# A change to a kernel

A Trainium2 kernel in raw Bass. Each change is traced through the code before it is run; then its result is given, and at the end why.

## The inputs

From the reference program:

~~~python
D_MODEL = 1024
BATCH = 1
SEQ = 128
DEPTH = 2
DEC_BATCH = 1
DEC_SEQ = 512
PAST_LEN = 128
GRID_W = 64
Q_BLOCK = 128
ROPE_BASE = 10000.0
NORM_EPS = 1e-6
HA = 4
DA = 64
HB = 4
NOPE = 64
ROPE_B = 32
VB = 128
Q_LORA = 192
KV_LORA = 128
HC = 8
NC = 64
W_LORA = 64
A_LORA = 64
G_LORA = 128
WKV_LN_EPS = 64e-5
WKV_DECAY_SCALE = 0.606531
HD = 8
PD = 64
G_SSM = 2
NS = 64
CHUNK = 128
D_INNER = HD * PD
CONV_CH = D_INNER + 2 * G_SSM * NS
F_FF = 2816
A_COLS = 3 * HA * 2 * DA
B_COLS = Q_LORA + KV_LORA + ROPE_B
C_COLS = 3 * HC * NC + 2 * W_LORA + 2 * A_LORA + G_LORA
D_COLS = D_INNER + CONV_CH + HD
MIX_WIDTH = HA * 2 * DA + HB * VB
kernel_name = 'hybrid_diffusion_trunk_step'
~~~

The reference program's inputs, by name, type and shape:

~~~text
x_prompt: float32 [1, 128, 1024]
x_sample: float32 [1, 512, 1024]
cache_l0_k: float32 [1, 4, 128, 128]
cache_l0_v: float32 [1, 4, 128, 128]
cache_l0_ckv: float32 [1, 128, 128]
cache_l0_kpe: float32 [1, 128, 32]
state_l1_wkv_fwd: float32 [1, 8, 64, 64]
state_l1_wkv_bwd: float32 [1, 8, 64, 64]
state_l1_ssm_fwd: float32 [1, 8, 64, 64]
state_l1_ssm_bwd: float32 [1, 8, 64, 64]
c: float32 [1, 1024]
c_ctx: float32 [1024]
ada_w_0: float32 [1024, 6144]
ada_b_0: float32 [6144]
norm1_0: float32 [1024]
norm2_0: float32 [1024]
ffn_up_0: float32 [1024, 5632]
ffn_conv_w_0: float32 [3, 5632]
ffn_conv_b_0: float32 [5632]
ffn_down_0: float32 [2816, 1024]
l0_w_in: float32 [1024, 1888]
l0_lambda_q1: float32 [64]
l0_lambda_k1: float32 [64]
l0_lambda_q2: float32 [64]
l0_lambda_k2: float32 [64]
l0_subln: float32 [128]
l0_q_norm: float32 [192]
l0_w_uq: float32 [192, 384]
l0_kv_norm: float32 [128]
l0_w_ukv: float32 [128, 768]
l0_w_out: float32 [1024, 1024]
ada_w_1: float32 [1024, 6144]
ada_b_1: float32 [6144]
norm1_1: float32 [1024]
norm2_1: float32 [1024]
ffn_up_1: float32 [1024, 5632]
ffn_conv_w_1: float32 [3, 5632]
ffn_conv_b_1: float32 [5632]
ffn_down_1: float32 [2816, 1024]
l1_w_in: float32 [1024, 3208]
l1_mu: float32 [1920]
l1_w0: float32 [2, 512]
l1_w2: float32 [2, 64, 512]
l1_a0: float32 [2, 512]
l1_a2: float32 [2, 64, 512]
l1_g2: float32 [128, 512]
l1_k_k: float32 [512]
l1_k_a: float32 [512]
l1_r_k: float32 [8, 64]
l1_ln_w: float32 [512]
l1_ln_b: float32 [512]
l1_conv_w: float32 [3, 768]
l1_conv_b: float32 [768]
l1_A_log: float32 [2, 8]
l1_dt_bias: float32 [2, 8]
l1_D: float32 [2, 8]
l1_gnorm: float32 [512]
l1_w_out: float32 [1024, 1024]
norm_f: float32 [1024]
~~~

## The kernel

This version passes the check below. Parts that the changes do not touch are left out, as marked.

~~~python
import math
from contextlib import ExitStack
import numpy as np
import concourse.bass as bass
from concourse import mybir
F32 = mybir.dt.float32
F32R = mybir.dt.float32r
ALU = mybir.AluOpType
ACT = mybir.ActivationFunctionType
AXX = mybir.AxisListType.X
P = 128
D = 1024
KT = D // P
NL, NP_, NPAST = 512, 128, 128
NT = NL + NP_
NK = NT + NPAST
FF = 2816
FT = FF // P
# ... lines 19 to 21 left out
QK = NOPE + ROPE
# ... lines 23 to 28 left out
RING = 2
BATCH = (24 - ADA_FIRST) // 2
COND0 = 2 * (BATCH - 1)
SLOT = 4096
SEG = ((0, NL), (NL, NT))
HALF = ((0, NT // 2), (NT // 2, NT))
DT_ROWS = ((0, 0), (8, 0), (16, 0), (32, 1), (40, 1), (48, 1), (64, 0), (96, 1))
def param_columns():
    at, n = {}, 0
# ... lines 38 to 44 left out
        at[name] = n
# ... lines 46 to 48 left out
    at, n = {}, 0
# ... lines 50 to 52 left out
        at[name] = (n, w)
        n += w
    return at, n
def build(nc, t_in, t_out):
# ... lines 57 to 59 left out
    with ctx:
        def sb(name, n, dt=F32):
            return ctx.enter_context(nc.sbuf_tensor(name, [P, n], dt))
        def sem(name):
            return ctx.enter_context(nc.semaphore(name))
        ps_all = ctx.enter_context(nc.psum_tensor("ps", [P, 8 * 512], F32))
        def bank(b, n=512, p0=0, p1=P):
            return ps_all[p0:p1, 512 * b:512 * b + n]
# ... lines 68 to 71 left out
        def rounded(name, over, at, n):
            return nc.alloc_sbuf_tensor_at(name, [P, n], F32R, offset=place[over] + 4 * at)
        ring = placed("ring", RING * SLOT)
# ... lines 75 to 79 left out
        ones = sb("ones", P)
        ident = sb("ident", P)
        blk = sb("blk", P)
        stat = placed("stat", 2 * NT)
        sqb = sb("sqb", 2 * NT)
        small = sb("small", 160)
        cond_b = sb("cond", COND0 + 32 * KT)
        WN = 30528
        work = placed("work", WN)
# ... lines 89 to 99 left out
        def tile(buf, t, a=0, b=NT, n=NT):
            return buf[:, t * n + a:t * n + b]
        h = lambda t, a=0, b=NT: tile(h_b, t, a, b)
        hn = lambda t, a=0, b=NT: tile(hn_b, t, a, b)
        merged = lambda t, a=0, b=NT: tile(merged_b, t, a, b)
        def pc(name, i=0, w=1, p0=0, p1=P):
            return par[p0:p1, PC[name] + i:PC[name] + i + w]
        blocks = []
# ... lines 108 to 136 left out
        full = [sem(f"block_loaded{i}") for i in range(RING)]
        parts_before = [[0] * (len(blocks) + 1) for _ in range(RING)]
        for n, (_, parts) in enumerate(blocks):
            for i in range(RING):
                parts_before[i][n + 1] = parts_before[i][n] + (len(parts) if n % RING == i else 0)
        released = []
        used = [0]
        def next_block(pe):
            n = used[0]
            used[0] += 1
            _, parts = blocks[n]
            pe.wait_ge(full[n % RING], 16 * parts_before[n % RING][n + 1])
            kt, width = parts[0][1], parts[0][4]
            return ring[:, (n % RING) * SLOT:(n % RING) * SLOT + kt * width].rearrange("p (k c) -> p k c", k=kt)
        S = {}
        def sg(name):
            if name not in S:
                S[name] = sem(name)
            return S[name]
        phase = sem("phase_left")
        phase_no = [0, 0, 0, 0]
        def leave_phase(eng, who):
            phase_no[who] += 1
            eng.drain().then_inc(phase, 1)
            eng.wait_ge(phase, 4 * phase_no[who])
        PE_, ACT_, DVE_, POOL_ = range(4)
# ... lines 163 to 169 left out
        def mm(pe, out, lhsT, rhs, first=True, last=True):
            return pe.matmul(out, lhsT, rhs, start=first, stop=last)
# ... lines 172 to 179 left out
        def pair_ap(pair, a=0, b=NT, p0=0, p1=P):
            return ps_all[p0:p1, 1024 * pair + a:1024 * pair + b]
        CUT = 3 * P
        EARLY, LATE = ((0, CUT),), ((CUT, NT),)
        def spair(pair, a=0, b=NT, p0=0, p1=P, cut=NT // 2):
            o = 1024 * pair + 512 - cut
            return ps_all[p0:p1, o + a:o + b]
        def project_split(pe, pair, wh, wl, xh, xl, nk, before=None, p1=P, toks=HALF, cut=NT // 2):
            for k in range(nk):
                if before is not None:
                    before(k)
                for w, x in ((wh, xh), (wh, xl), (wl, xh)):
                    for a, b in toks:
                        ins = mm(pe, spair(pair, a, b, 0, p1, cut), w(k), x(k, a, b), k == 0 and w is wh and x is xh,
                                 k == nk - 1 and w is wl)
            return ins
# ... lines 196 to 232 left out
        def batch_turn(pe, g):
            pe.wait_ge(sg("ada_rowed"), ADA_FIRST + g + 1)
            for m in range(4):
                ins = mm(pe, bank(7)[:, 32 * m:32 * m + 2 * BATCH], ada_row(g)[:, P * m:P * m + P], group_sum)
            ins.then_inc(sg("ada_cols"), 1)
# ... lines 238 to 309 left out
        def res_units(s):
            late = 4 if s % 2 == 0 else 2
            return [(m, 0, NT) for m in range(KT - late)] + [(m, 0, CUT) for m in range(KT - late, KT)] + \
                [(m, CUT, NT) for m in range(KT - late, KT)]
        RES0 = [sum(len(res_units(i)) for i in range(s)) for s in range(5)]
# ... lines 315 to 318 left out
        find_unit = lambda s, m, a: [i for i, (m2, a2, b2) in enumerate(res_units(s)) if m2 == m and a2 <= a < b2][0]
# ... lines 320 to 325 stand in the diff
            old = [v for v in range(u) if res_units(s)[v][0] >= 1 and res_units(s)[v][1] < b and res_units(s)[v][2] > a]
            if m >= 1 and old:
                act.wait_ge(sg("norm_added"), added_by(s, old[-1]))
            act.activation(tile(sqb, min(m, 1), a, b), h(m, a, b), ACT.Square).then_inc(sg("norm_sq"), 1)
# ... lines 330 to 336 left out
        def residual_dve(dve, s, u, gate, psum):
            m, a, b = res_units(s)[u]
            dve.wait_ge(sg("res_prod"), RES0[s] + u + 1)
            for c, x, y in by_cond(a, b):
                ins = dve.scalar_tensor_tensor(h(m, x, y), psum(u % 2, x, y), gate(m, c), h(m, x, y), ALU.mult, ALU.add)
            ins.then_inc(sg("res_done"), 1)
        early_psum = lambda pair, a, b: spair(pair, a, b, cut=CUT)
        def part_sum(pe, s, p):
            a, b = PARTS[p]
            for i, m in enumerate((6, 7)):
                u = find_unit(s, m, a)
                if i == 0:
                    pe.wait_ge(sg("norm_added"), added_by(s, u))
                else:
                    pe.wait_ge(sg("norm_sq"), KT + RES0[s] + u + 1)
                for c in range(a // P, b // P):
                    ins = pe.matmul(bank(6 + p)[:, c - a // P:c - a // P + 1], tile(sqb, i)[:, P * c:P * c + P], ones[:, 0:1],
                                    start=i == 0 and c == a // P, stop=i == 1, skip_group_check=True)
            ins.then_inc(sg("norm_sum"), 1)
        def part_turn(pe, s, p):
            a, b = PARTS[p]
            pe.wait_ge(sg("norm_rep"), part_sem(s, p))
            for c in range(a // P, b // P):
                ins = pe.transpose(bank(6 + p)[:, P * c - a:P * c - a + P], stat[:, NT + P * c:NT + P * c + P], ident[:, :])
            ins.then_inc(sg("norm_turned"), 1)
        def part_root(act, s, p):
            a, b = PARTS[p]
            act.wait_ge(sg("norm_sum"), part_sem(s, p))
            act.activation(small[:, 110 + a // P:110 + b // P], bank(6 + p, (b - a) // P), ACT.Sqrt, bias=small[:, 16:17],
                           scale=1.0 / D).then_inc(sg("norm_root"), 1)
# ... lines 367 to 371 left out
        def part_spread(dve, s, p, ch):
# ... lines 373 to 376 left out
            dve.tensor_copy(stat[:, NT + a:NT + b].rearrange("p (c x) -> p c x", x=P),
                            r.unsqueeze(2).to_broadcast([P, (b - a) // P, P])).then_inc(sg("norm_rep"), 1)
        def part_scale(dve, s, p, t, gain):
# ... lines 380 to 382 left out
            for c, x, y in by_cond(a, b):
# ... lines 384 to 396 stand in the diff
                if shift is not None and t >= 2:
# ... lines 398 to 400 left out
            if shift is not None:
                part_lo(dve, s, p, KT - 2, shift)
# ... lines 403 to 409 stand in the diff
                m, a, b = units[u]
                if u >= 2:
                    pe.wait_ge(sg("res_done"), RES0[s] + u - 1)
                for k in range(KT):
                    if before is not None:
                        before(k)
                    for x, y in SEG if b - a == NT else ((a, b),):
# ... lines 417 to 425 stand in the diff
            for u in range(4, 8):
                unit(u)
            unit(8, lambda k: part_sum(pe, s, 0) if k == 4 else None)
            part_turn(pe, s, 0)
            for u in range(9, 12):
                unit(u)
            released.append((sg("res_prod"), RES0[s] + 12))
# ... lines 433 to 438 stand in the diff
            part_root(act, s, 0)
# ... lines 440 to 448 left out
        def wout_dve(dve, s, gate, gain, shift, ch):
            for u in range(8):
                if u >= 4:
# ... lines 452 to 458 stand in the diff
                if t in (2, 4):
# ... lines 460 to 468 left out
        tk = area(W0)
# ... lines 470 to 472 left out
        def conv3_dve(dve, acc, psrc, w0, w2, ch, final=None):
# ... lines 474 to 481 left out
        wh_b = rounded("w_hi", "work", W0 + (FT + 4) * NT, 2 * SLOT)
        assert W0 + (FT + 4) * NT + 2 * SLOT <= WN
        wl_b = rounded("w_lo", "ring", 0, RING * SLOT)
        xh_b, xl_b = rounded("x_hi_r", "merged", 0, KT * NT), rounded("x_lo_r", "work", 0, KT * NT)
        xh = lambda t, a=0, b=NT: tile(xh_b, t, a, b)
        xl = lambda t, a=0, b=NT: tile(xl_b, t, a, b)
# ... lines 488 to 490 left out
        def gh(t, a=0, b=NT):
            for buf, n in ((gh_stat, 2), (xl_b, KT), (xh_b, KT), (gh_conv, 4)):
                if t < n:
# ... lines 494 to 499 stand in the diff
            if part == 0:
                act.wait_ge(full[n % RING], 16 * parts_before[n % RING][n + 1])
                if f >= 2:
                    act.wait_ge(*released[n - 2])
            w = (SLOT if f < FT // 2 else FT * P) // parts
            act.activation(wh_b[:, SLOT * (f % 2) + w * part:SLOT * (f % 2) + w * part + w],
                           ring[:, SLOT * (n % RING) + w * part:SLOT * (n % RING) + w * part + w], ACT.Copy)\
                .then_inc(sg("w_hi"), 1)
            w_parts["act"] += 1
        def w_lo_dve(dve, l, f, part, parts):
# ... lines 510 to 513 left out
            at = SLOT * (n % RING) + w * part
            dve.tensor_tensor(wl_b[:, at:at + w], ring[:, at:at + w],
                              wh_b[:, SLOT * (f % 2) + w * part:SLOT * (f % 2) + w * part + w].bitcast(F32), ALU.subtract)\
                .then_inc(sg("w_lo"), 1)
        w_parts = {"act": 0, "dve": 0}
        WP = 4
        PARTS_AT = ((0,), (1, 2), (3,), ())
        def split_block(pe, l, f):
# ... lines 522 to 528 stand in the diff
            s = 2 * l
            for b in range(FT // 2):
                wh, wl = split_block(pe, l, b)
                def column(n, toks=HALF, before=None):
                    c = 256 * (n % 2) + P * (n // 2 % 2)
                    return project_split(pe, n % 3, lambda k: wh[:, k, c:c + P], lambda k: wl[:, k, c:c + P], xh, xl, KT,
                                         before, toks=toks, cut=up_cut(n))
# ... lines 536 to 555 left out
            def unit(u, before=None):
                m, a, b = units[u]
                if m not in ws:
                    ws[m] = split_block(pe, l, FT // 2 + m)
                wh, wl = ws[m]
                if u >= 2:
                    pe.wait_ge(sg("res_done"), RES0[s] + u - 1)
                project_split(pe, u % 2, lambda k: wh[:, k, :], lambda k: wl[:, k, :], gh, gl, FT, before,
                              toks=HALF if b - a == NT else ((a, b),), cut=NT // 2 if b - a == NT else CUT)\
                    .then_inc(sg("res_prod"), 1)
# ... lines 566 to 666 left out
        tk = area(W0)
# ... lines 668 to 677 left out
        def rope(dve, x, x_raw, psum, cos, sin, ch, p0=0, p1=P, done=None):
# ... lines 679 to 864 left out
                dve.tensor_tensor(xl(t), hn(t), xh(t).bitcast(F32), ALU.subtract).then_inc(sg("x_lo"), 1)
# ... lines 866 to 913 left out
        latent_at = lambda hd: 2 * hd + 2 if hd < 3 else 7
        context_at = lambda hd: 2 * hd + 1 if hd < 3 else 8
        def att_pe(pe, g):
# ... lines 917 to 992 left out
                    value(hd, 0)
# ... lines 994 to 1001 stand in the diff
            x = f"att{g}_"
# ... lines 1003 to 1014 left out
            def out(hd):
                act.wait_ge(sg(x + "values"), latent_at(hd))
                act.activation(merged(4 * g + hd, 0, NL), bank(6), ACT.Copy).then_inc(sg(x + "out"), 1)
            def context_out(hd):
                act.wait_ge(sg(x + "values"), context_at(hd))
                act.activation(merged(4 * g + hd, NL, NT), bank(5)[:, P:2 * P], ACT.Copy).then_inc(sg(x + "out"), 1)
# ... lines 1021 to 1035 left out
            for u in range(ROUNDS):
# ... lines 1037 to 1039 left out
                if r == 2 and hd >= 0:
                    context_out(hd)
                exps(u, 0)
# ... lines 1043 to 1055 stand in the diff
            x = f"att{g}_"
            def maximum(u, s):
# ... lines 1058 to 1063 left out
            def weigh(u, s):
# ... lines 1065 to 1072 left out
                if s == 0:
                    ins = dve.tensor_scalar(pb, pb, small[:, c + 4:c + 5], None, ALU.mult)
                    ins.then_inc(sg(x + ("half" if g == 0 else "probs")), 1)
                else:
                    pb2 = pr_b[:, (u % 2) * 2 * NT + NT:(u % 2) * 2 * NT + NT + w]
                    ch(dve.tensor_tensor(small[:, c + 4:c + 5], small[:, c + 4:c + 5], small[:, NEGLAM:NEGLAM + 1], ALU.mult))
# ... lines 1079 to 1084 stand in the diff
                    maximum(u, 1)
                    weigh(u, 0)
                    weigh(u, 1)
                else:
# ... lines 1089 to 1096 stand in the diff
        SUB8_OF = small[:, SUB8:SUB8 + 1]
        sub_square = lambda t, a=0, b=NT: merged(4 + t, a, b)
        sub_rows = sqb[:, 0:NT]
        def sub_factor(pe, i):
            if i == 0:
                pe.wait_ge(sg("sub_spread"), 1)
            else:
                pe.wait_ge(sg("sub_scaled"), i)
# ... lines 1105 to 1115 left out
            dve.scalar_tensor_tensor(part, part, SUB8_OF, factor, ALU.mult, ALU.mult).then_inc(sg("sub_scaled"), 1)
# ... lines 1117 to 1202 left out
        CB = WN - 15 * NT - 3 * 512
        tk = area(CB)
# ... lines 1205 to 1209 left out
        low = lambda i, a=0, b=NT: tile(low_b, i, a, b)
        tk = area(W0)
        zg_b, xs_b, bc_b, dq_b = tk(4 * NT), tk(4 * NT), tk(2 * NT), tk(NT)
        SSD0 = W0 + 11 * NT
        KK_ROOT, MUH, MU1, DSUM, KA1, EXPA = 24, 64, 79, 94, 98, 102
        IN_W = KT * 264
# ... lines 1216 to 1238 left out
        dt_turn, dq_round = stat[0:104, 2 * NT - 40:2 * NT], gh_stat[0:56, NT:2 * NT]
# ... lines 1240 to 1305 left out
        SILU_N = (4, 5, 6, 7, 8, 9, 0, 1, 2, 3)
        def mix1_act(act):
            act.activation(small[0:56, EXPA:EXPA + 1], pc("A_log", 0, 1, 0, 56), ACT.Exp).then_inc(sg("dt_steps"), 1)
            act.wait_ge(sg("mu_ready"), 1)
            for n in range(26):
# ... lines 1311 to 1325 left out
                if 13 <= n < 13 + len(SILU_N):
                    act.wait_ge(sg("p1_done"), 10)
                    buf, t, _ = p1_dst(SILU_N[n - 13])
                    act.activation(tile(buf, t), tile(buf, t), ACT.Silu).then_inc(sg("p1_silu"), 1)
                for j in KK_AT.get(n, ()):
                    act.wait_ge(sg("dq_ready"), 1)
                    act.wait_ge(sg("p1_done"), 16 + j)
                    if j >= 2:
                        act.wait_ge(sg("head_sum"), 1 + j - 1)
                    act.activation(tile(sqb, j % 2), k_(j), ACT.Square, scale=pc("k_k", j)).then_inc(sg("head_sq"), 1)
                if n == 23:
# ... lines 1337 to 1345 stand in the diff
        def decay_dve(dve, ch):
# ... lines 1347 to 1350 left out
            dve.tensor_scalar(dq_b[64:104, :], dq_b[64:104, :], 1e-37, None, ALU.max).then_inc(sg("sp_abs"), 1)
# ... lines 1352 to 1367 left out
        def mix1_dve(dve, ch):
# ... lines 1369 to 1377 left out
            for n in range(26):
# ... lines 1379 to 1382 left out
                    dve.tensor_copy(tile(zg_b, n), spair(n % 3, cut=in_cut(n))).then_inc(sg("p1_done"), 1)
                elif n == 10:
# ... lines 1385 to 1389 left out
                    dve.wait_ge(sg("p1_done"), n + 1)
                    softplus_start_dve(dve)
                else:
                    c += 1
                    dve.wait_ge(sg("p1_centre"), c)
                    buf, t, _ = p1_dst(n)
                    w0, _, w2, _ = p1_taps(n)
                    conv3_dve(dve, lambda a, b: tile(buf, t, a, b), lambda a, b: spair(n % 3, a, b), w0, w2, ch,
# ... lines 1398 to 1411 stand in the diff
        SSD_C = SSD0 + 2 * IN_W
        assert SSD_C + NT + 6 * P + 8 + 512 + 2 * P + 512 <= CB
        tk = area(0)
# ... lines 1415 to 1478 stand in the diff
                d, c = UNITS[u]
# ... lines 1480 to 1496 stand in the diff
                pe.wait_ge(sg("ssd_ct"), u + 1)
# ... lines 1498 to 1528 left out
        def ssd_act(act):
            for u in range(10):
# ... lines 1531 to 1538 left out
                act.activation(er(u), bank(4), ACT.Exp).then_inc(sg("ssd_er"), 1)
# ... lines 1540 to 1543 left out
                for hd in range(8):
                    ins = act.activation(M3[:, hd, :], ps_all[:, 1024 * x + P * hd:1024 * x + P * hd + P], ACT.Exp,
                                         bias=tokD[:, 40 * c + 32 * d + hd:40 * c + 32 * d + hd + 1])
# ... lines 1547 to 1552 stand in the diff
            for u in range(10):
# ... lines 1554 to 1563 left out
                pool.tensor_tensor(by_head(xde_b, 512 * x), by_head(xtok, 512 * c),
                                   de_b[:, 8 * x:8 * x + 8].unsqueeze(2).to_broadcast([P, 8, 64]), ALU.mult).then_inc(sg("ssd_xde"), 1)
# ... lines 1566 to 1572 stand in the diff
                d, c = UNITS[u]
                dve.wait_ge(sg("ssd_de"), u + 1)
                M = M_b[:, 1024 * (u % 2):1024 * (u % 2) + 1024].rearrange("p (g r t) -> p g r t", g=2, r=4)
                dve.tensor_tensor(M, M, gram_b[:, c, :, :].unsqueeze(2).to_broadcast([P, 2, 4, P]), ALU.mult).then_inc(sg("ssd_m"), 1)
            def back(u):
                d, c = UNITS[u]
# ... lines 1579 to 1585 stand in the diff
                dve.tensor_tensor(y4, y4, yp, ALU.add).then_inc(sg("ssd_yread"), 1)
                if UNITS.index((1 - d, c)) < u:
# ... lines 1588 to 1596 left out
                for r in range(4):
                    ins = dve.scalar_tensor_tensor(S3[:, r, :], S3[:, r, :], er3[:, r, end:end + 1], bank(7, 256)[:, 64 * r:64 * r + 64],
                                                   ALU.mult, ALU.add)
                ins.then_inc(sg("ssd_state"), 1)
# ... lines 1601 to 1608 stand in the diff
        NC, CL, JOBS = NT // 64, 64, 8
        GSZ = NC * 2 * 192
        tk = area(0)
# ... lines 1612 to 1653 left out
        TURNED = (0, "scan", 1, 2, 3)
# ... lines 1655 to 1936 left out
        def wkv_dve(dve, ch):
            for at, name in ((0, "w0"), (8, "a0")):
# ... lines 1939 to 1944 stand in the diff
                ch(dve.memset(AR_b[:, at:at + 64], 0.0))
# ... lines 1946 to 1948 left out
            for kind, n, i in wkv_order():
# ... lines 1950 to 1953 left out
                if kind == "spread":
# ... lines 1955 to 1959 left out
                    else:
                        at = KK_ROOT + 10 * TURNED[n]
# ... lines 1962 to 2108 left out
        tk = area(0)
# ... lines 2110 to 2142 left out
            def unit(u, ks):
                if 4 in ks:
                    pe.wait_ge(sg("y_centred"), 3 + u)
                    if u == 0:
                        units["w"] = next_block(pe)
                for k in ks:
                    if k < 4:
                        pe.wait_ge(sg("y_gated"), k + 1)
                    for a, b in SEG:
                        ins = mm(pe, pair_ap(u, a, b), units["w"][:, k, P * u:P * u + P], merged(k, a, b), k == 4, k == 3)
                if 3 in ks:
                    ins.then_inc(sg("res_prod"), 1)
# ... lines 2155 to 2203 left out
        block = ctx.enter_context(nc.Block())
        @block.tensor
        def _(pe):
# ... lines 2207 to 2217 left out
            mix0_pe(pe)
            leave_phase(pe, PE_)
# ... lines 2220 to 2231 stand in the diff
            wkv_pe(pe)
            leave_phase(pe, PE_)
            begun = post_pe(pe)
# ... lines 2235 to 2239 left out
        def _(act):
# ... lines 2241 to 2246 left out
            mix0_act(act)
            leave_phase(act, ACT_)
# ... lines 2249 to 2255 stand in the diff
            part_root(act, 1, 1)
# ... lines 2257 to 2263 stand in the diff
            wkv_act(act)
            leave_phase(act, ACT_)
# ... lines 2266 to 2271 left out
        def _(dve):
# ... lines 2273 to 2296 left out
            up0_dve(dve, ch)
            att_dve(dve, 1, ch)
# ... lines 2299 to 2312 stand in the diff
            wkv_dve(dve, ch)
            leave_phase(dve, DVE_)
# ... lines 2315 to 2322 left out
        def _(pool):
# ... lines 2324 to 2341 left out
            pool.dma_start(rt_b[:, 0:P], cs("ident")).then_inc(sg("m0_loaded"), 16)
            pool.dma_start(rt_b[:, P:2 * P], cs("ident")).then_inc(sg("m0_loaded"), 16)
# ... lines 2344 to 2347 left out
            store(t_out["kpe"], kpe_b[64:QK, KP0:NK])
# ... lines 2349 to 2355 stand in the diff
            for dst, src in ((w2s, t_in["l1_w2"].rearrange("i r n -> (i r) n")), (a2s, t_in["l1_a2"].rearrange("i r n -> (i r) n")),
# ... lines 2357 to 2363 stand in the diff
            store(t_out["ssm"], sst)
# ... lines 2365 to 2369 left out
            for p, (a, b) in enumerate(PARTS):
                for t in range(0, KT, 4):
                    pool.wait_ge(sg("norm_scaled"), part_count(3, p, t + 3))
# ... lines 2373 to 2379 stand in the diff
            for n, (_, parts) in enumerate(blocks):
                if n == first_after_wkv:
                    sp.wait_ge(phase, 4 * WKV_LEFT)
                if n >= RING:
                    sp.wait_ge(*released[n - RING])
                for src, kt, c0, width, row in parts:
                    dst = ring[:, (n % RING) * SLOT:(n % RING) * SLOT + kt * row].rearrange("p (k c) -> p k c", k=kt)
                    sp.dma_start(dst[:, :, c0:c0 + width], src).then_inc(full[n % RING], 16)
def pack_columns(v):
    return np.ascontiguousarray(np.asarray(v).reshape(-1, P).T)
def shape_constants():
    at, n = const_columns()
# ... lines 2392 to 2437 left out
        for part in range(3):
# ... lines 2439 to 2449 left out
    at, n = param_columns()
# ... lines 2451 to 2475 left out
    small = np.zeros((P, 2), np.float32)
# ... lines 2477 to 2518 left out
~~~

## The check

Each version is built for the chip and then run in the instruction-level simulator with its race detector on. The run must end, and the outputs must be finite and agree with the reference within bounds. A version can fail by a data race, a semaphore race, a deadlock, NaN or inf, wrong values, a read of memory that it has not written, or a refusal by the build. The simulator fills memory that was never written with NaN and refuses most reads of bytes that still belong to an earlier tile.

## Change 1, to the kernel above

~~~diff
--- before.py
+++ after.py
@@ -320,6 +320,8 @@
         by_cond = lambda a, b: [(c, max(a, s), min(b, e)) for c, (s, e) in enumerate(SEG) if max(a, s) < min(b, e)]
         part_sem = lambda s, p: 2 + 2 * s + p
         part_count = lambda s, p, t: KT + 2 * KT * s + KT * p + t + 1
+        x_count = lambda s, p, t: KT + part_count(s, p, t)
+        OUT_TILES = KT
         def res_square(act, s, u):
             m, a, b = res_units(s)[u]
             act.wait_ge(sg("res_done"), RES0[s] + u + 1)
@@ -384,13 +386,13 @@
                 ins = dve.scalar_tensor_tensor(hn(t, x, y), h(t, x, y), gain(t, c), bank(6 + p)[:, x - a:y - a], ALU.mult, ALU.mult)
             ins.then_inc(sg("norm_scaled"), 1)
         def part_lo(dve, s, p, t, shift):
-            dve.wait_ge(sg("x_hi"), part_count(s, p, t))
+            dve.wait_ge(sg("x_hi"), x_count(s, p, t))
             for c, x, y in by_cond(*PARTS[p]):
                 ins = dve.scalar_tensor_tensor(xl(t, x, y), hn(t, x, y), shift(t, c), xh(t, x, y).bitcast(F32),
                                                ALU.add, ALU.subtract)
             ins.then_inc(sg("x_lo"), 1)
         def x_ready(pe, s, p, k):
-            pe.wait_ge(sg("x_lo"), part_count(s, p, k))
+            pe.wait_ge(sg("x_lo"), x_count(s, p, k))
         def part_tiles(dve, s, p, gain, shift, beside=None):
             for t in range(KT):
                 part_scale(dve, s, p, t, gain)
@@ -403,7 +405,65 @@
                 part_lo(dve, s, p, KT - 1, shift)
         def g_eff(n):
             return lambda t, c: geff[:, 16 * n + 2 * t + c:16 * n + 2 * t + c + 1]
-        def wout_pe(pe, s, begun=None):
+        def out_hi_act(act, t, src, a, b):
+            return act.activation(xl(t, a, b), src, ACT.Copy)
+        def out_lo_dve(dve, t, src, a, b):
+            return dve.tensor_tensor(xh(t, a, b), src, xl(t, a, b).bitcast(F32), ALU.subtract)
+        def out_w_hi(act, b, part):
+            n = wout_first[0] + b
+            if part == 0:
+                act.wait_ge(full[n % RING], 16 * parts_before[n % RING][n + 1])
+            w = SLOT // WP
+            act.activation(wh_b[:, SLOT * b + w * part:SLOT * b + w * part + w],
+                           ring[:, SLOT * (n % RING) + w * part:SLOT * (n % RING) + w * part + w], ACT.Copy)\
+                .then_inc(sg("w_hi"), 1)
+            w_parts["act"] += 1
+        def out_w_lo(dve, b, part):
+            n = wout_first[0] + b
+            w_parts["dve"] += 1
+            dve.wait_ge(sg("w_hi"), w_parts["dve"])
+            w = SLOT // WP
+            at = SLOT * (n % RING) + w * part
+            dve.tensor_tensor(wl_b[:, at:at + w], ring[:, at:at + w],
+                              wh_b[:, SLOT * b + w * part:SLOT * b + w * part + w].bitcast(F32), ALU.subtract)\
+                .then_inc(sg("w_lo"), 1)
+        def wout0_pe(pe):
+            s, units = 0, res_units(0)
+            v = lambda buf, at: buf[:, at:at + SLOT].rearrange("p (k c) -> p k c", k=KT)
+            w = {}
+            def block(b):
+                n = wout_first[0] + b
+                next_block(pe)
+                w[b] = v(wh_b, SLOT * b), v(wl_b, SLOT * (n % RING))
+            def operands(k):
+                if k % 2 == 0:
+                    pe.wait_ge(sg("w_lo"), k // 2 + 1)
+                pe.wait_ge(sg("x_lo"), OUT_TILES + k + 1)
+            def unit(u, before=None):
+                m, a, b = units[u]
+                if u >= 2:
+                    pe.wait_ge(sg("res_done"), RES0[s] + u - 1)
+                wh, wl = w[m // 4]
+                c = P * (m % 4)
+                project_split(pe, u % 2, lambda k: wh[:, k, c:c + P], lambda k: wl[:, k, c:c + P], xl, xh, KT, before,
+                              toks=HALF if b - a == NT else ((a, b),), cut=NT // 2 if b - a == NT else CUT)\
+                    .then_inc(sg("res_prod"), 1)
+            block(0)
+            unit(0, operands)
+            batch_turn(pe, 1)
+            for u in range(1, 4):
+                unit(u)
+            released.append((sg("res_prod"), RES0[s] + 4))
+            block(1)
+            pe.wait_ge(sg("w_lo"), 2 * WP)
+            for u in range(4, 8):
+                unit(u)
+            unit(8, lambda k: part_sum(pe, s, 0) if k == 4 else None)
+            part_turn(pe, s, 0)
+            for u in range(9, 12):
+                unit(u)
+            released.append((sg("res_prod"), RES0[s] + 12))
+        def wout_pe(pe, s, begun):
             units = res_units(s)
             w = [begun, None]
             def unit(u, before=None):
@@ -417,9 +477,7 @@
                         to = pair_ap(u % 2, x, y) if b - a == NT else early_psum(u % 2, x, y)
                         ins = mm(pe, to, w[m // 4][:, k, P * (m % 4):P * (m % 4) + P], merged(k, x, y), k == 0, k == KT - 1)
                 ins.then_inc(sg("res_prod"), 1)
-            if begun is None:
-                w[0] = next_block(pe)
-            for u in range(0 if begun is None else 2, 4):
+            for u in range(2, 4):
                 unit(u)
             released.append((sg("res_prod"), RES0[s] + 4))
             w[1] = next_block(pe)
@@ -433,6 +491,9 @@
         def wout_act(act, s, shift):
             for u in range(8):
                 res_square(act, s, u)
+                if s == 0 and u < 2:
+                    for part in (2 * u, 2 * u + 1):
+                        out_w_hi(act, 1, part)
                 if u == 3:
                     for part in range(WP):
                         w_hi_act(act, s // 2, 0, part, WP)
@@ -452,7 +513,10 @@
                     w_lo_dve(dve, s // 2, 0, u - 4, WP)
                 if u >= 1:
                     res_add(dve, s, u - 1)
-                residual_dve(dve, s, u, gate, pair_ap if u < 4 else early_psum)
+                residual_dve(dve, s, u, gate, early_psum if u >= 4 else spair if s == 0 else pair_ap)
+                if s == 0 and u < 2:
+                    for part in (2 * u, 2 * u + 1):
+                        out_w_lo(dve, 1, part)
             part_spread(dve, s, 0, ch)
             residual_dve(dve, s, 8, gate, early_psum)
             def beside(t):
@@ -494,6 +558,7 @@
                     return tile(buf, t, a, b)
                 t -= n
         NF = FT // 2 + KT
+        wout_first = [[n for n, b in enumerate(blocks) if b[0] == "wout"][2 * l] for l in range(2)]
         f_first = [[n for n, b in enumerate(blocks) if b[0] == "up"][FT // 2 * l] for l in range(2)]
         def w_hi_act(act, l, f, part, parts):
             n = f_first[l] + f
@@ -522,7 +587,7 @@
             n = f_first[l] + f
             w = next_block(pe)
             kt, width = blocks[n][1][0][1], blocks[n][1][0][4]
-            pe.wait_ge(sg("w_lo"), WP * (NF * l + f + 1))
+            pe.wait_ge(sg("w_lo"), WP * (2 + NF * l + f + 1))
             v = lambda buf, slot: buf[:, SLOT * slot:SLOT * slot + kt * width].rearrange("p (k c) -> p k c", k=kt)
             return v(wh_b, f % 2), v(wl_b, n % RING)
         def ffn_pe(pe, l):
@@ -994,8 +1059,7 @@
             for kt in range(5):
                 value(3, kt)
             context_value(3)
-            if g == 1:
-                batch_turn(pe, 1)
+        OUT_SPLIT_AT = (5, 6, 7, 8, 12, 16, 20)
         def att_act(act, g):
             maps = 2 - g
             units = att_units()
@@ -1043,13 +1107,29 @@
                 if g == 0:
                     exps(u, 1)
                 turned_out(u - 1)
+                if g == 1 and u in OUT_SPLIT_AT:
+                    t = OUT_SPLIT_AT.index(u)
+                    if t == 0:
+                        act.wait_ge(sg("sub_scaled"), 5)
+                    if t >= 4:
+                        act.wait_ge(sg(x + "out"), latent_at(t - 4))
+                    out_hi_act(act, t, merged(t), 0, NT).then_inc(sg("x_hi"), 1)
             if g == 0:
                 for hd in range(2):
                     up0_query_act(act, hd)
                 for t in range(3):
                     sub_square_act(act, t)
-            out(3)
-            context_out(3)
+                out(3)
+                context_out(3)
+            else:
+                out_w_hi(act, 0, 0)
+                out_w_hi(act, 0, 1)
+                act.wait_ge(sg(x + "values"), latent_at(3))
+                out_hi_act(act, 7, bank(6), 0, NL)
+                act.wait_ge(sg(x + "values"), context_at(3))
+                out_hi_act(act, 7, bank(5)[:, P:2 * P], NL, NT).then_inc(sg("x_hi"), 1)
+                out_w_hi(act, 0, 2)
+                out_w_hi(act, 0, 3)
         def att_dve(dve, g, ch):
             maps = 2 - g
             units = att_units()
@@ -1079,6 +1159,9 @@
                     dve.wait_ge(sg(x + "half"), u + 1)
                     dve.scalar_tensor_tensor(pb, pb2, small[:, c + 4:c + 5], pb, ALU.mult, ALU.add)\
                         .then_inc(sg(x + "probs"), 1)
+            def split_rest(t):
+                dve.wait_ge(sg("x_hi"), OUT_TILES + t + 1)
+                out_lo_dve(dve, t, merged(t), 0, NT).then_inc(sg("x_lo"), 1)
             for u in range(len(units)):
                 maximum(u, 0)
                 if g == 0:
@@ -1089,8 +1172,18 @@
                     weigh(u - 1, 0)
                     if u < 5:
                         sub_scale_dve(dve, u)
+                    if u - 1 in OUT_SPLIT_AT:
+                        split_rest(OUT_SPLIT_AT.index(u - 1))
             if g == 1:
                 weigh(len(units) - 1, 0)
+                out_w_lo(dve, 0, 0)
+                split_rest(6)
+                out_w_lo(dve, 0, 1)
+                dve.wait_ge(sg("x_hi"), OUT_TILES + KT)
+                out_lo_dve(dve, 7, bank(6), 0, NL)
+                out_lo_dve(dve, 7, bank(5)[:, P:2 * P], NL, NT).then_inc(sg("x_lo"), 1)
+                out_w_lo(dve, 0, 2)
+                out_w_lo(dve, 0, 3)
             batch_take_rows(dve, g)
             if g == 1:
                 batch_take_cols(dve, 1)
@@ -1337,9 +1430,6 @@
                     act.wait_ge(sg("head_sum"), 1 + 4)
                     act.activation(small[:, KK_ROOT:KK_ROOT + 40], bank(6, 40), ACT.Sqrt, bias=small[:, 17:18])\
                         .then_inc(sg("head_root"), 1)
-            act.wait_ge(sg("p1_done"), 26)
-            act.activation(low(0), low(0), ACT.Tanh)
-            act.activation(low(2), low(2), ACT.Sigmoid).then_inc(sg("low_ready"), 1)
         spa, dA, cumA = sqb[:, 0:NT], sqb[:, NT:2 * NT], stat[:, 0:NT]
         def softplus_start_dve(dve):
             dve.scalar_tensor_tensor(spa[0:104, :], dq_b[0:104, :], -1.0, dq_b[0:104, :], ALU.mult, ALU.max).then_inc(sg("sp_abs"), 1)
@@ -1398,14 +1488,19 @@
                               sg("p1_done"))
                     if n == 14:
                         decay_dve(dve, ch)
+                    if n == 16:
+                        ssd_tables_dve(dve, ch)
+                    if 17 <= n < 22:
+                        ssd_expand(dve, n - 17)
                     if n == 24:
                         dve.wait_ge(sg("head_root"), 2)
                         dve.reciprocal(small[:, KK_ROOT:KK_ROOT + 40], small[:, KK_ROOT:KK_ROOT + 40])
             dve.wait_ge(sg("p1_done"), 26)
         tk = area(SSD0 + 2 * 512)
-        tk(9 * P)
         btok, tokD, de_b = tk(5 * P), tk(5 * 40), tk(16)
-        ident_r, never_r = rounded("ident_r", "work", SSD0 + 1024, P), rounded("never_r", "work", SSD0 + 1024 + P, 8 * P)
+        RING_REST = KT * 264
+        ident_r, never_r = rounded("ident_r", "ring", SLOT + RING_REST, P), rounded("never_r", "ring", SLOT + RING_REST + P, 8 * P)
+        assert RING_REST + 9 * P <= 3840 - 256 and RING_REST + 3 * 512 <= SLOT
         tk = area(SSD0 + 2 * IN_W)
         c_reset, c_sel, c_rmask, _, c_gm = tk(NT), tk(6 * P), tk(8), tk(512), tk(2 * P)
         sst = tk(2 * 256)
@@ -1415,64 +1510,67 @@
         M_b, _, er_b, ct_b = tk(2 * 1024), tk(2 * 512), tk(2 * 512), tk(2 * 512)
         sel_r = rounded("sel_r", "work", SSD_C + NT, 6 * P)
         EXP_ORDER = (0, 3, 1, 2, 4)
-        EXP_AT = (SSD_C + NT + 6 * P + 8, SSD0 + 3032, SSD0 + 3032 + 512, 2048, 2048 + 512)
-        assert 1024 + 9 * P + 640 + 200 + 16 == 3032 and 3032 + 1024 <= 2 * IN_W
-        exp_r = [rounded(f"exp_r{i}", "work", at, 512) for i, at in enumerate(EXP_AT)]
-        er = lambda u: er_b[:, 512 * (u % 3):512 * (u % 3) + 512] if u % 3 < 2 else stat[:, 0:512]
+        exp_r = [rounded(f"exp_r{i}", "ring", RING_REST + 512 * i, 512) for i in range(3)] + \
+            [rounded("exp_r3", "work", SSD_C + NT + 6 * P + 8, 512), rounded("exp_r4", "work", SSD_C, 512)]
+        er = lambda u: er_b[:, 512 * (u % 3):512 * (u % 3) + 512] if u % 3 < 2 else work[:, 2048:2560]
         xde_b = work[:, SSD0:SSD0 + 2 * 512]
         xtok = merged_b[:, 0:5 * 512]
         UNITS = [(d, c) for s in range(4) for d, c in ((0, s), (1, 3 - s))] + [(0, 4), (1, 4)]
-        gram_b = sqb[:, 0:10 * P].rearrange("p (c g t) -> p c g t", c=5, g=2)
+        gram_b = ring[:, 0:10 * P].rearrange("p (c g t) -> p c g t", c=5, g=2)
         def ssd_expand(dve, i):
             c = EXP_ORDER[i]
-            dve.tensor_tensor(exp_r[c][0:56, :].rearrange("p (r t) -> p r t", t=P),
-                              dq_b[0:56, P * c:P * c + P].unsqueeze(1).to_broadcast([56, 4, P]),
-                              c_rmask[0:56, 0:4].unsqueeze(2).to_broadcast([56, 4, P]), ALU.mult).then_inc(sg("ssd_rows"), 1)
-        def ssd_prep_dve(dve, ch):
+            dve.tensor_tensor(exp_r[c][:, :].rearrange("p (r t) -> p r t", t=P),
+                              dq_b[:, P * c:P * c + P].unsqueeze(1).to_broadcast([P, 4, P]),
+                              c_rmask[:, 0:4].unsqueeze(2).to_broadcast([P, 4, P]), ALU.mult).then_inc(sg("ssd_rows"), 1)
+        def ssd_tables_dve(dve, ch):
             ch(dve.tensor_scalar(never_r[:, :].rearrange("p (d k t) -> p d k t", d=2, k=4),
                                  c_gm[:, :].rearrange("p (d t) -> p d t", d=2).unsqueeze(2).to_broadcast([P, 2, 4, P]),
                                  1e30, -1e30, ALU.mult, ALU.add))
             ch(dve.tensor_copy(sel_r[:, :], c_sel))
             dve.tensor_copy(ident_r[:, :], ident[:, :]).then_inc(sg("ssd_never"), 1)
-            for i in range(4):
-                ssd_expand(dve, i)
-            for t in range(4):
-                ins = dve.tensor_scalar(merged(4 + t), tile(xs_b, t), small[:, DSUM + t:DSUM + t + 1], None, ALU.mult)
-            ins.then_inc(sg("ssd_skip"), 1)
-            for c in range(5):
+        PREP_BANKS = ((0, 1, 4), (6, 7, 5), (2, 3, 4), (0, 1, 5), (6, 7, 4))
+        PREP_SKIP = ((), (0, 1), (2,), (3,), ())
+        def ssd_prep_dve(dve, ch):
+            for c, (_, mixed, second) in enumerate(PREP_BANKS):
                 dve.wait_ge(sg("ssd_tok"), c + 1)
-                dve.tensor_copy(gram_b[:, c, 0, :], bank(2 * (c % 2) + 1)[:, 256:384])
-                dve.tensor_copy(gram_b[:, c, 1, :], bank(4 + c % 2, P)).then_inc(sg("ssd_grcp"), 1)
+                dve.tensor_copy(gram_b[:, c, 0, :], bank(mixed)[:, 256:384])
+                dve.tensor_copy(gram_b[:, c, 1, :], bank(second, P)).then_inc(sg("ssd_grcp"), 1)
+                for t in PREP_SKIP[c]:
+                    dve.tensor_scalar(merged(4 + t), tile(xs_b, t), small[:, DSUM + t:DSUM + t + 1], None, ALU.mult)\
+                        .then_inc(sg("ssd_skip"), 1)
             dve.wait_ge(sg("ssd_grcp"), 5)
+            dve.wait_ge(sg("p1_silu"), 10)
         def ssd_prep_act(act):
-            for c in range(5):
+            for c, (tokens, mixed, _) in enumerate(PREP_BANKS):
                 act.wait_ge(sg("ssd_tok"), c + 1)
-                if c >= 1:
-                    act.wait_ge(sg("ssd_grcp"), c)
-                b0 = 2 * (c % 2)
-                act.activation(xtok[:, 512 * c:512 * c + 512], bank(b0), ACT.Copy).then_inc(sg("ssd_xtok"), 1)
+                act.activation(xtok[:, 512 * c:512 * c + 512], bank(tokens), ACT.Copy)
+                act.activation(btok[:, P * c:P * c + P], bank(mixed)[:, 0:P], ACT.Copy)
                 act.wait_ge(sg("ssd_grcp"), c + 1)
-                act.activation(btok[:, P * c:P * c + P], bank(b0 + 1)[:, 0:P], ACT.Copy)
-                act.activation(tokD[:, 40 * c:40 * c + 40], bank(b0 + 1)[:, P:P + 40], ACT.Copy)\
-                    .then_inc(sg("ssd_tokcp"), 1)
+                act.activation(tokD[:, 40 * c:40 * c + 40], bank(mixed)[:, P:P + 40], ACT.Copy).then_inc(sg("ssd_tokcp"), 1)
+                if c == 0:
+                    act.activation(de_b[:, 0:1], ones[:, 0:1], ACT.Exp)
         def ssd_prep_pe(pe):
             pe.wait_ge(sg("dq_ready"), 1)
             pe.wait_ge(sg("dt_steps"), 4)
             pe.wait_ge(sg("p1_silu"), 10)
-            for c in range(5):
-                if c >= 2:
+            for c, (tokens, mixed, second) in enumerate(PREP_BANKS):
+                if c == 0:
+                    pe.wait_ge(sg("p1_done"), 25)
+                elif c == 1:
+                    pe.wait_ge(sg("head_root"), 2)
+                else:
                     pe.wait_ge(sg("ssd_tokcp"), c - 1)
-                b0 = 2 * (c % 2)
+                    if c == 2:
+                        pe.wait_ge(sg("p1_done"), 26)
                 for t in range(4):
-                    pe.transpose(bank(b0)[:, P * t:P * t + P], tile(xs_b, t, P * c, P * c + P), ident[:, :])
-                pe.transpose(bank(b0 + 1)[:, 0:P], bc_b[:, P * c:P * c + P], ident[:, :])
-                mm(pe, bank(b0 + 1)[:, P:P + 40], dq_b[0:104, P * c:P * c + P], dt_turn)
+                    pe.transpose(bank(tokens)[:, P * t:P * t + P], tile(xs_b, t, P * c, P * c + P), ident[:, :])
+                pe.transpose(bank(mixed)[:, 0:P], bc_b[:, P * c:P * c + P], ident[:, :])
+                mm(pe, bank(mixed)[:, P:P + 40], dq_b[0:104, P * c:P * c + P], dt_turn)
                 for g in range(2):
                     p0 = 64 * g
-                    ins = mm(pe, bank(b0 + 1)[:, 256:384] if g == 0 else bank(4 + c % 2, P),
+                    ins = mm(pe, bank(mixed)[:, 256:384] if g == 0 else bank(second, P),
                              bc_b[p0:p0 + 64, P * c:P * c + P], bc_b[p0:p0 + 64, NT + P * c:NT + P * c + P])
                 ins.then_inc(sg("ssd_tok"), 1)
-            pe.wait_ge(sg("ssd_tokcp"), 5)
             pe.wait_ge(sg("ssd_never"), 1)
         def ssd_pe(pe):
             def decays(u):
@@ -1480,17 +1578,21 @@
                 pe.wait_ge(sg("ssd_rows"), EXP_ORDER.index(c) + 1)
                 if u >= 2:
                     pe.wait_ge(sg("ssd_exp"), u - 1)
+                else:
+                    pe.wait_ge(sg("ssd_tokcp"), 4)
                 for half in range(2):
                     to = bank(2 * (u % 2) + half)
                     pe.matmul(to, ident_r[:, :], never_r[:, 512 * d:512 * d + 512], start=True, stop=False, skip_group_check=True)
-                    ins = pe.matmul(to, sel_r[0:56, P * (3 * d + half):P * (3 * d + half) + P], exp_r[c][0:56, :],
+                    ins = pe.matmul(to, sel_r[:, P * (3 * d + half):P * (3 * d + half) + P], exp_r[c][:, :],
                                     start=False, stop=True, skip_group_check=True)
                 ins.then_inc(sg("ssd_seg"), 1)
             def rows(u):
                 d, c = UNITS[u]
-                if u >= 1:
+                if u == 0:
+                    pe.wait_ge(sg("ssd_tokcp"), 5)
+                else:
                     pe.wait_ge(sg("ssd_er"), u)
-                mm(pe, bank(4), sel_r[0:56, P * (3 * d + 2):P * (3 * d + 3)], exp_r[c][0:56, :]).then_inc(sg("ssd_acum"), 1)
+                mm(pe, bank(4), sel_r[:, P * (3 * d + 2):P * (3 * d + 3)], exp_r[c][:, :]).then_inc(sg("ssd_acum"), 1)
             def back(u):
                 d, c = UNITS[u]
                 x = u % 2
@@ -1547,6 +1649,9 @@
                 ins.then_inc(sg("ssd_exp"), 1)
                 act.wait_ge(sg("ssd_exp"), u + 1)
                 act.activation(de_b[:, 8 * x:8 * x + 8], M3[:, :, end], ACT.Copy).then_inc(sg("ssd_de"), 1)
+            act.wait_ge(sg("p1_done"), 26)
+            act.activation(low(0), low(0), ACT.Tanh)
+            act.activation(low(2), low(2), ACT.Tanh, scale=0.5).then_inc(sg("low_ready"), 1)
         def ssd_pool(pool, loads):
             by_head = lambda b, o: b[:, o:o + 512].rearrange("p (h t) -> p h t", t=64)
             pool.wait_ge(sg("ssd_tokcp"), 5)
@@ -1566,7 +1671,7 @@
                 pool.wait_ge(sg("ssd_xde"), u + 1)
                 if 1 <= u <= len(loads):
                     pool.wait_ge(sg("ssd_tok"), 5)
-                    pool.wait_ge(sg("ssd_skip"), 1)
+                    pool.wait_ge(sg("ssd_skip"), 4)
                     pool.dma_start(*loads[u - 1]).then_inc(sg("wkv_loaded"), 16)
         def ssd_dve(dve, ch):
             def weigh(u):
@@ -1579,7 +1684,7 @@
                 x = u % 2
                 end = P - 1 if d == 0 else 0
                 if u == 0:
-                    dve.wait_ge(sg("ssd_skip"), 1)
+                    dve.wait_ge(sg("ssd_skip"), 4)
                 dve.wait_ge(sg("ssd_y"), u + 1)
                 y4 = merged_b[:, 4 * NT:8 * NT].rearrange("p (g t n) -> p g t n", g=2, n=NT)[:, :, :, P * c:P * c + P]
                 yp = ps_all[:, 512 * 5:512 * 7].rearrange("p (g t n) -> p g t n", g=2, n=P)[:, :, 0:2, :]
@@ -1601,8 +1706,6 @@
             for u in range(11):
                 if u < 10:
                     weigh(u)
-                if u == 1:
-                    ssd_expand(dve, 4)
                 if u >= 1:
                     back(u - 1)
             dve.wait_ge(sg("ssd_state"), 10)
@@ -1939,6 +2042,8 @@
                 ch(dve.tensor_scalar(hb_b[:, at:at + 8], pc(name, 0, 8), 0.5, None, ALU.mult))
             ch(dve.tensor_scalar(hb_b[:, 16:20], pc("k_a", 0, 4), 0.5, None, ALU.mult))
             dve.tensor_scalar(hb_b[:, 20:24], pc("k_a", 0, 4), -0.5, 1.0, ALU.mult, ALU.add).then_inc(sg("wkv_half"), 1)
+            dve.wait_ge(sg("low_ready"), 1)
+            ch(dve.tensor_scalar(low(2), low(2), 0.5, 0.5, ALU.mult, ALU.add))
             ch(dve.memset(pv_b[:, :], 1.0))
             ch(dve.memset(sw65[:, :, 0], 0.0))
             for at in (0, 1344):
@@ -2220,12 +2325,10 @@
             att_pe(pe, 0)
             up0_pe(pe)
             att_pe(pe, 1)
-            leave_phase(pe, PE_)
-            wout_pe(pe, 0)
+            wout0_pe(pe)
             ffn_pe(pe, 0)
             leave_phase(pe, PE_)
             mix1_pe(pe)
-            leave_phase(pe, PE_)
             ssd_prep_pe(pe)
             ssd_pe(pe)
             leave_phase(pe, PE_)
@@ -2249,7 +2352,6 @@
             att_act(act, 0)
             up0_act(act)
             att_act(act, 1)
-            leave_phase(act, ACT_)
             wout_act(act, 0, lambda t, c: mod(0, 3, t, c))
             ffn_act(act, 0, lambda t, c: mod(1, 0, t, c))
             leave_phase(act, ACT_)
@@ -2257,7 +2359,6 @@
             for t in range(KT):
                 part_hi(act, 1, 1, t, lambda t, c: mod(1, 0, t, c))
             mix1_act(act)
-            leave_phase(act, ACT_)
             ssd_prep_act(act)
             ssd_act(act)
             leave_phase(act, ACT_)
@@ -2299,14 +2400,12 @@
             dve.wait_ge(sg("ada_taken"), ADA_FIRST + 2)
             for l, i in ((0, 1), (1, 0), (1, 1)):
                 ada_gain(dve, l, i, ch)
-            leave_phase(dve, DVE_)
             wout_dve(dve, 0, lambda t, c: mod(0, 2, t, c), g_eff(1), lambda t, c: mod(0, 3, t, c), ch)
             ffn_dve(dve, 0, g_eff(2), lambda t, c: mod(1, 0, t, c), ch)
             leave_phase(dve, DVE_)
             part_spread(dve, 1, 1, ch)
             part_tiles(dve, 1, 1, g_eff(2), lambda t, c: mod(1, 0, t, c))
             mix1_dve(dve, ch)
-            leave_phase(dve, DVE_)
             ssd_prep_dve(dve, ch)
             ssd_dve(dve, ch)
             leave_phase(dve, DVE_)
@@ -2349,7 +2448,6 @@
             pool.wait_ge(sg("stored"), 16 * outs[0])
             up0_pool(pool)
             leave_phase(pool, POOL_)
-            leave_phase(pool, POOL_)
             for dst, src in ((c_reset, cs("reset")), (c_sel, cs("sel6")), (c_rmask, cs("rmask")), (c_gm, cs("gmask")),
                              (sst, t_in["ssm0"])):
                 pool.dma_start(dst, src).then_inc(sg("ssd_loaded"), 16)
@@ -2357,7 +2455,6 @@
                              (g2s, t_in["l1_g2"])):
                 pool.dma_start(dst, src).then_inc(sg("lora_loaded"), 16)
             pool.wait_ge(sg("lora_loaded"), 48)
-            leave_phase(pool, POOL_)
             ssd_pool(pool, ((c_reset2, cs("reset65")), (c_wmask, cs("wmask")), (c_wlev, cs("wlev")), (c_id64, cs("id64")),
                             (s0_b, t_in["wkv0"])))
             leave_phase(pool, POOL_)
@@ -2373,7 +2470,7 @@
                     store(t_out["yT"][P * t:P * t + 4 * P, a:b].rearrange("(t p) n -> p t n", p=P),
                           hn_b[:, NT * t:NT * t + 4 * NT].rearrange("p (t n) -> p t n", n=NT)[:, :, a:b])
             pool.wait_ge(sg("stored"), 16 * outs[0])
-        WKV_LEFT = 6
+        WKV_LEFT = 4
         first_after_wkv = max(n for n, b in enumerate(blocks) if b[0] == "win") + 1
         @block.sync
         def _(sp):
~~~

### Trace

1. Hunks in order.
- `x_count` adds 8 to the `x_hi`/`x_lo` waits; `part_lo` and `x_ready` use it.
- `out_hi_act`, `out_lo_dve`, `out_w_hi`, `out_w_lo` and `wout0_pe` are new. They split `merged` into `xl` (high part) and `xh` (low part), and split the wout weights into `wh_b`/`wl_b`.
- `wout_pe` loses its `begun is None` path. `wout_act`/`wout_dve` split block 1, and layer 0 residuals read `spair`.
- `split_block` waits on `WP * (2 + ...)`.
- `att_pe` loses `batch_turn(pe, 1)`; `att_act`/`att_dve` gain splits.
- The tanh/sigmoid on `low` moves to the end of `ssd_act`, with a DVE fix-up in `wkv_dve`.
- The SSD tables move into `mix1_dve` and onto the ring; expansion covers 128 rows; prep banks follow `PREP_BANKS`.
- Two `leave_phase` calls per engine go; `WKV_LEFT` is 4.

2. Phase counts. PE, ACT and DVE each lose the leave after `att(1)` and the leave after `mix1`. Pool loses one after `up0_pool` and one after the `lora_loaded` wait. Each engine loses two, and 6 - 2 = 4, so the barriers still match and the SP wait lands on the same one.

3. `x_hi`/`x_lo` counts. The attention split posts one of each per tile, t = 0..7, on top of 8. `split_rest(0)` waits for 9 and `operands(7)` waits for `x_lo` 16. `x_count(0,0,0)` = 8 + 8 + 1 = 17 is the first count after those 16. The norm count `part_count` stays unshifted for `norm_scaled`. Consistent.

4. Split order in attention. DVE takes indices 0..5 in the loop through `u - 1`, then 6 explicitly, then 7. ACT takes t = 6 at u = 20. `ROUNDS` is hidden, but `turned_out(u - 1)` fits a round past the last unit. For t = 4 the wait is `out` >= `latent_at(0)` = 2, and `context_at(0)` = 1 comes before it, so both halves of the tile are written. `latent_at(1)` = 4 and `latent_at(2)` = 6 serve t = 5 and 6. `out_lo_dve` overwrites `merged(t)` only after `x_hi` shows that ACT has read it. For t = 7 each engine reads banks 6 and 5, DVE after ACT. One PSUM input and one SBUF input are legal for VectorE.

5. Do PE's writes to banks 0 to 3 race the attention readers now that a barrier is gone? Unit 0 first waits for `w_lo` >= 1. That comes from `out_w_lo(dve, 0, 0)`, after the last `weigh`, and it waits for `w_hi` 1, which ACT posts after its rounds. Both readers are past the scores. Bank 7 in `batch_turn` is written after unit 0; bank 6 in `part_sum` comes after `x_lo` 16. `batch_take_rows` follows DVE's splits and needs no residual, so `ada_rowed`, `batch_turn` and `batch_take_cols` form no cycle.

6. `wh_b` and ring reuse. Block 0 feeds units 0..3 (m = 0..3) and block 1 feeds units 4..11. ACT writes block 1 into the second slot after `res_square` 0 and 1; DVE follows each residual and waits on `w_hi`, so each trip progresses. `w_hi_act(.., 0, ..)` at u = 3 waits for a ring block that loads only after `released` = `res_prod` 4, so slot 0 is no longer read. Slot 1 is protected the same way by 12. The eight extra parts equal `2 * WP`, matching `split_block`. `w_lo` k//2 + 1 fits 1024 columns, two k rows per part. Whether attention's buffers reach the `wh_b` bytes stands in left-out lines.

7. PSUM layout for wout0. Full units use cut 320, so halves 0..320 and 320..640 fall either side of column 512; DVE reads `spair` with the same default cut. Early and late units use cut 384 on both sides. They agree.

8. SSD tables on the ring. `exp_r0..2` occupy 2112..3648 of slot 0; `ident_r`/`never_r` occupy 2112..3264 of slot 1. `exp_r4` covers `c_reset`, written at n = 21 after `decay_dve` at n = 14. `exp_r3` sits on the unused 512. `er` 2 now uses 2048..2560, the unnamed piece after `M_b`, and is written after PE's mix1 reads. `gram_b` on ring 0..1280 is written after `ssd_tok` 1, when PE has issued and finished all win matmuls.

9. Do 128-row reads of `dq_b` meet unwritten or racing bytes? What rows past 104 hold stands in left-out lines, and the constants of `sel_r` are left out too. Rows 64:104 are changed by ACT for `dt_steps` 4. `ssd_expand` at n = 17 follows a `p1_centre` wait, and ACT works in order, so a logarithm issued in an earlier ACT round is ordered. The exact round is in left-out lines; no printed line contradicts it.

10. Prep banks. c = 0 uses 0, 1, 4: n = 24 used pair 0 and n = 23 pair 2, and `p1_done` 25 covers both. c = 1 uses 6, 7, 5 after `head_root` 2. c = 2 waits for `p1_done` 26, covering pair 1 from n = 25, and `tokcp` 1, covering bank 4. c = 3 and 4 wait for `tokcp` 2 and 3. `decays` waits for 4 and `rows` for 5. Reuse is closed.

11. Do two engines now read one bank together? The `btok` copy from `bank(mixed)[:, 0:P]` comes before `act.wait_ge(sg("ssd_grcp"), c + 1)`, while DVE reads `bank(mixed)[:, 256:384]`. Both wait only on `ssd_tok`. The Trainium skill (PSUM page) says reads against reads by two engines on one bank collide. The columns are disjoint and no write is involved, so results are unaffected in a byte-level model. ACT first copies 512 columns of another bank, while DVE's mixed copy is 128 columns and comes first; the skips after c = 1 can delay DVE. This stays open.

12. `low`. Sigmoid(x) = 0.5 tanh(x/2) + 0.5; `scale=0.5` and DVE's 0.5, 0.5 give it, after `low_ready`. PE's use of `low(2)` is left out.

13. Weighing. Counts, phases, bank reuse and ring lifetimes agree. The riskiest access is the `btok` read beside the gram read, a possible bank conflict that has only reads and disjoint columns; the `ssd_grcp` wait closes reuse but not the overlap. For the removed attention barrier, the `w_lo` wait in `operands` is the closing line. A pass is forecast, with a PSUM conflict as the leading alternative.

Verdict before the run: it passes the check (chance of passing: 60 in 100).

### Result

The version failed with a data race.

~~~text
PsumBankConflict: PSUM bank conflict (core 0): DVE READ(ps) and the earlier Activation READ(ps) both use PSUM bank 1, partitions 0-31, and nothing orders them: the earlier instruction is Activation instruction #551 and engine DVE is only synchronized with Activation instructions through #549.
Prior Instruction I-16659 : ACT Activation out=[dt.float32@work_set+13184:[[30528, 128], [1, 128]]] in=[dt.float32@ps_set+512:[[4096, 128], [1, 128]], 0, 1, 0] func=ActivationFunctionType.Copy 
Current Instruction I-19566 : DVE TensorCopy wait:S[ssd_tok]>=1 out=[dt.float32@ring_set:[[8192, 128], [1, 128]]] in=[dt.float32@ps_set+768:[[4096, 128], [1, 128]]] 
~~~

## Trying a fix

Step 11 found this. Activation #551 is the `btok` read of bank 1 (ps+512); the DVE `TensorCopy` at ps+768 is the gram read there, waiting only for `ssd_tok` 1. The `ssd_grcp` wait must precede `btok`; `tokD` already follows it, and all five rounds share the loop.

~~~diff
--- before.py
+++ after.py
@@ -1545,6 +1545,6 @@
                 act.wait_ge(sg("ssd_tok"), c + 1)
                 act.activation(xtok[:, 512 * c:512 * c + 512], bank(tokens), ACT.Copy)
+                act.wait_ge(sg("ssd_grcp"), c + 1)
                 act.activation(btok[:, P * c:P * c + P], bank(mixed)[:, 0:P], ACT.Copy)
-                act.wait_ge(sg("ssd_grcp"), c + 1)
                 act.activation(tokD[:, 40 * c:40 * c + 40], bank(mixed)[:, P:P + 40], ACT.Copy).then_inc(sg("ssd_tokcp"), 1)
                 if c == 0:
~~~

Both Activation reads of `bank(mixed)` now follow the gram reads in every round, while the `xtok` read uses a bank that DVE does not touch in that round. No count changes and `ssd_grcp` needs only `ssd_tok`, so no cycle arises. PE reuse still waits for `ssd_tokcp`. What remains is a fault hidden behind this one, in the 128-row expansion or in regions whose owners are in left-out lines. Chance of passing: 80 in 100.

The patched version passed the check.

The passing run confirms that the reversed pair was what stopped the check; the patched version was not run on a chip. The patch cures the fault. It gives up the overlap of the `btok` copy with the two gram copies of the same round, while the `xtok` copy stays ahead of the wait.

## Why change 1 failed

Two engines may not be unordered on one PSUM bank and quadrant, even read against read and on disjoint columns; the check applies this rule and the PSUM page states it. In the earlier passing kernel the `ssd_grcp` wait stood before the `btok` copy and so protected it.

On a chip the page measures a PSUM collision for this pairing, with wrong data for the readers. Whether these two copies overlap in time was not run; ACT's 512-column copy comes first, but from c = 2 the `PREP_SKIP` work can delay DVE.

The trace in hindsight. Step 11 found the exact pair and then set it aside: "no write is involved, so results are unaffected in a byte-level model". It assumed that the check judges bytes, though the page it cited says that reads against reads collide on disjoint columns, and the check section says that the simulator runs with its race detector on.

Its remark that ACT copies 512 columns first concerns timing, which orders nothing. The removed line order, with `ssd_grcp` ahead of `btok`, showed what had protected the copies.

Step 13 repeats the error by leaving the pair open and forecasting a pass. Step 10 checked the banks only for reuse by PE, not for two readers. The patched version passed, so no second fault stood behind this one in the check.

To carry over. When a change moves a copy out of PSUM ahead of a semaphore wait, list each other engine that touches the same bank in the same 32-partition quadrant in that interval, reads included, and require that semaphores order the two; disjoint columns and expected timing do not excuse the pair.
